# A change to a kernel

A Trainium2 kernel in Tile. Each change is traced through the code before it is run; then its result is given, and at the end why.

## The inputs

From the reference program:

~~~python
D_MODEL = 1024
BATCH = 1
SEQ = 1024
DEPTH = 1
CTX_LEN = 256
GRID_W = 64
D_CONV = 1024
CONV_W = 3
N_HEADS = 8
DK = 64
DV = 128
D_MLSTM = N_HEADS * DV
D_FF = 4 * D_MODEL
CHUNK = 128
N_DIR = 2
N_BRANCH = 2
EPS = 1e-6
STATE_SPLITS = (N_HEADS * DK, D_MLSTM, N_DIR * N_HEADS, N_DIR * N_HEADS)
REST_SPLITS = (N_HEADS * DK, D_MLSTM, D_CONV, D_CONV, D_CONV, N_BRANCH * D_MODEL)
COL_SPLITS = STATE_SPLITS + REST_SPLITS
D_IN = sum(COL_SPLITS)
N_STATE_COLS = sum(STATE_SPLITS)
COL_OFFSETS = tuple(np.cumsum(COL_SPLITS)[:-1].tolist())
STATE_OFFSETS = tuple(np.cumsum(STATE_SPLITS)[:-1].tolist())
F_GATE_OFFSET = N_HEADS * DK + D_MLSTM + N_DIR * N_HEADS
kernel_name = "hybrid_conv_mlstm_prefix_dit"
_drawn_inputs = setup_inputs
def setup_inputs(seed: int = 0) -> dict:
    key = jax.random.key(seed)
    ks = jax.random.split(key, 20)
    def nrm(k, shape, s):
        return jax.random.normal(k, shape, jnp.float32) * s
    b_in = nrm(ks[7], (DEPTH, D_IN), 0.02)
    b_in = b_in.at[:, F_GATE_OFFSET:F_GATE_OFFSET + N_DIR * N_HEADS].add(
        jnp.tile(jnp.linspace(3.0, 6.0, N_HEADS), N_DIR))
    return {
        "x": nrm(ks[0], (BATCH, SEQ, D_MODEL), 1.0),
        "c": nrm(ks[1], (BATCH, D_MODEL), 1.0),
        "ctx": nrm(ks[2], (BATCH, CTX_LEN, D_MODEL), 1.0),
        "c_ctx": nrm(ks[3], (D_MODEL,), 1.0),
        "w_mod": nrm(ks[4], (DEPTH, D_MODEL, 6 * D_MODEL), 0.5 * D_MODEL ** -0.5),
        "b_mod": nrm(ks[5], (DEPTH, 6 * D_MODEL), 0.02),
        "norm1_w": 1.0 + nrm(ks[6], (DEPTH, D_MODEL), 0.02),
        "w_in": nrm(ks[8], (DEPTH, D_MODEL, D_IN), D_MODEL ** -0.5),
        "b_in": b_in,
        "conv_w": nrm(ks[9], (DEPTH, CONV_W, D_CONV), 0.5),
        "mlstm_norm_w": 1.0 + nrm(ks[10], (DEPTH, D_MLSTM), 0.02),
        "w_conv_out": nrm(ks[11], (DEPTH, D_CONV, D_MODEL), D_CONV ** -0.5),
        "w_mlstm_out": nrm(ks[12], (DEPTH, D_MLSTM, D_MODEL), D_MLSTM ** -0.5),
        "w_out": nrm(ks[13], (DEPTH, D_MODEL, D_MODEL), D_MODEL ** -0.5),
        "norm2_w": 1.0 + nrm(ks[14], (DEPTH, D_MODEL), 0.02),
        "w_ff1": nrm(ks[15], (DEPTH, D_MODEL, D_FF), D_MODEL ** -0.5),
        "w_ff2": nrm(ks[16], (DEPTH, D_FF, D_MODEL), D_FF ** -0.5),
        "final_norm_w": 1.0 + nrm(ks[17], (D_MODEL,), 0.02),
    }
def setup_inputs(seed=0):
    import zlib
    import numpy as np
    out = dict(_drawn_inputs(seed))
    spreads = {}
    factors = {'ctx': 24.792,
     'c_ctx': 27.344,
     'norm1_w': 6.798,
     'mlstm_norm_w': 64.0,
     'norm2_w': 48.784,
     'final_norm_w': 8.045,
     'w_mlstm_out': 3.082}
    for name, (base, spread) in spreads.items():
        noise = np.random.default_rng([zlib.crc32(name.encode()), seed]).standard_normal(out[name].shape)
        drawn = base * np.exp(spread * noise) if base else spread * noise
        out[name] = __import__('jax').numpy.asarray(drawn.astype(out[name].dtype))
    for name, factor in factors.items():
        out[name] = (out[name] * factor).astype(out[name].dtype)
    return out
~~~

## The kernel

This version passes the check below. Parts that the changes do not touch are left out, as marked.

~~~python
from contextlib import ExitStack
import concourse.bass as bass
import concourse.tile as tile
from concourse import mybir
from concourse._compat import with_exitstack
F32 = mybir.dt.float32
F32R = mybir.dt.float32r
AF = mybir.ActivationFunctionType
ALU = mybir.AluOpType
PSUM = bass.MemoryType.PSUM
P = 128
D = 1024
KT = 8
T = 1024
TT = 8
NCTX = 2
H = 8
NF = 32
EPS = 1e-6
NPG = 37
NPG2 = 4
PUMP = 1000.0
F32N = (11, 13, 15)
MOD_RATE = 0.16
U_K, U_Q, U_O, U_X, U_GC, U_GB, U_MA, U_MB = 0, 4, 8, 16, 24, 32, 40, 48
NUNIT = 56
COLS = {}
_off = 0
for _name, _n in (("unit_b", NUNIT), ("n1", 8), ("n2", 8), ("mn", 8), ("cw", 24), ("bmod", 48), ("c2", 16)):
    COLS[_name] = (_off, _n)
    _off += _n
NCOL = _off
CST = {}
_off = 0
for _name, _n in (("ident", 128), ("mask", 256), ("ones", 128), ("ident2", 128), ("flip", 128), ("dsel", 128), ("t2", 64), ("tri", 256), ("e", 8), ("sel", 16), ("selt", 128), ("selc", 16), ("selct", 32), ("ec", 2), ("comb", 2)):
    if _name == "ident2":
        NCST0 = _off
    CST[_name] = (_off, _n)
    _off += _n
NCST = _off
@with_exitstack
def tile_block(ctx: ExitStack, tc: tile.TileContext, x, cx, w_mod, w_v0, w_v, w_unit, w_conv, w_mls, w_o, w_f1, w_f2, cols_d, rows_d, cst_d, out):
    nc = tc.nc
    V, A, G, PE, SY = nc.vector, nc.scalar, nc.gpsimd, nc.tensor, nc.sync
    cpool = ctx.enter_context(tc.tile_pool(name="cpool", bufs=1))
    dpool = ctx.enter_context(tc.tile_pool(name="dpool", bufs=1, space=bass.MemoryType.DRAM))
    pg = ctx.enter_context(tc.tile_pool(name="pg", bufs=NPG))
    ws = ctx.enter_context(tc.tile_pool(name="ws", bufs=2))
    def dma(dst, src, pin=True):
        i = SY.dma_start(dst, src)
        if pin:
            tc.keep_in_program_order(i)
    uid = [0]
    def nm(s):
        uid[0] += 1
        return f"{s}_{uid[0]}"
    def page(shape, dt=F32, name="pg"):
        return pg.tile(shape, dt, tag="pg", name=nm(name))
    def half(name):
        return ws.tile([P, 512], F32, tag="half", name=nm(name), bufs=4)
    cols = cpool.tile([P, NCOL], F32, name="cols")
    cst0 = cpool.tile([P, NCST0], F32, name="cst0")
    cst1 = page([P, NCST - NCST0], name="cst1")
    def col(name, i=0, n=1):
        o = COLS[name][0] + i
        return cols[:, o : o + n]
    def C(name):
        o, n = CST[name]
        if o < NCST0:
            return cst0[:, o : o + n]
        return cst1[:, o - NCST0 : o - NCST0 + n]
    ident, flip = C("ident"), C("flip")
    mask = C("mask").rearrange("p (d t) -> p d t", d=2)
    def split(src, hi, lo, eng_hi=None, eng_lo=None, pin=False):
        a = V.tensor_copy(hi, src) if eng_hi is V else A.activation(hi, src, AF.Copy)
        if pin:
            tc.keep_in_program_order(a)
        b = (eng_lo or G).tensor_tensor(lo, src, hi.bitcast(F32), op=ALU.subtract)
        if pin:
            tc.keep_in_program_order(b)
    def load_w_now(src, eng_lo=None, eng_hi=None):
        n = 1024
        st = ws.tile([P, n], F32, tag="wst", name=nm("wst"))
        dma(st, src, pin=False)
        hi = ws.tile([P, n], F32R, tag="whi", name=nm("whi"))
        lo = ws.tile([P, n], F32R, tag="wlo", name=nm("wlo"))
        split(st, hi, lo, eng_hi, eng_lo)
        return hi, lo
    stream, ready = [], []
    def fetch(n=1):
        while stream and len(ready) < n:
            ready.append(load_w_now(*stream.pop(0)))
    def take():
        fetch(1)
        w = ready.pop(0)
        fetch(1)
        return w
    pumps = []
    credit = [0.0]
    def pump_one():
        while pumps:
            try:
                next(pumps[0])
                return
            except StopIteration:
                pumps.pop(0)
    def pump(ns):
        credit[0] += ns
        while credit[0] >= PUMP:
            credit[0] -= PUMP
            pump_one()
    def drain():
        while pumps:
            pump_one()
    dma(cols, cols_d)
    ps_es = ExitStack()
    wm = ps_es.enter_context(tc.tile_pool(name="wm", bufs=2))
    psg = ps_es.enter_context(tc.tile_pool(name="psg", bufs=3, space=PSUM))
    psm = ps_es.enter_context(tc.tile_pool(name="psm", bufs=1, space=PSUM))
    def bank(tag="g"):
        if tag == "g":
            return psg.tile([P, 512], F32, tag="g", name=nm("psg"))
        return psm.tile([P, 512], F32, tag=tag, name=nm("ps" + tag), bufs=2 if tag == "o" else 1)
    sig = cpool.tile([P, 16], F32, name="sig")
    A.activation(sig, col("c2", 0, 16), AF.Sigmoid)
    sil = cpool.tile([P, 8, 2], F32, name="sil")
    V.tensor_tensor(sil, col("c2", 0, 16).rearrange("p (v k) -> p k v", v=2), sig.rearrange("p (v k) -> p k v", v=2), op=ALU.mult)
    silr = cpool.tile([P, 8, 4], F32R, name="silr")
    V.tensor_copy(silr[:, :, 0:2], sil)
    V.tensor_tensor(silr[:, :, 2:4], sil, silr[:, :, 0:2].bitcast(F32), op=ALU.subtract)
    sil4 = cpool.tile([P, 8, 4], F32, name="sil4")
    V.memset(sil4, 0.0)
    V.tensor_copy(sil4[:, :, 0:2], sil)
    eps_c = cpool.tile([P, 1], F32, name="eps_c")
    V.memset(eps_c, EPS)
    xs = {}
    def load_x(t, src):
        xt = page([P, D], name="x")
        dma(xt, src)
        return xt
    def wide(st, eng_hi=None, eng_lo=None):
        hi, lo = page([P, 1024], F32R, "whi"), page([P, 1024], F32R, "wlo")
        split(st, hi, lo, eng_hi, eng_lo, pin=True)
        return hi, lo
    def load_wide(src, **kw):
        st = page([P, 1024], name="wst")
        dma(st, src)
        return wide(st, **kw)
    def load_wide_s(src, **kw):
        st = ws.tile([P, 1024], F32, tag="wst", name=nm("wst"))
        dma(st, src)
        return wide(st, **kw)
    dma(cst0, cst_d[:, :NCST0])
    def rstd_of(xt, scratch):
        ss = ws.tile([P, 1], F32, tag="ss", name=nm("ss"))
        A.activation(scratch, xt, AF.Square, accum_out=ss)
        sd = ws.tile([P, 1], F32, tag="sd", name=nm("sd"))
        A.activation(sd, ss, AF.Sqrt, bias=eps_c, scale=1.0 / D)
        rs = ws.tile([P, 1], F32, tag="rs", name=nm("rs"))
        V.reciprocal(rs, sd)
        return rs
    xT = [page([P, 2, 512], name="xT") for _ in range(4)]
    def hat(t):
        xh = page([P, D], name="xh")
        rs = rstd_of(xs[t], xh)
        V.tensor_scalar(xh, xs[t], rs, None, op0=ALU.mult)
        xs[t] = xh
    def features(tiles, ks, put):
        for k in ks:
            b = bank(("m0", "m1")[k % 2])
            for j, t in enumerate(tiles):
                PE.transpose(b[:, j * P : (j + 1) * P], xs[t][:, k * P : (k + 1) * P], ident)
            put(k, b[:, : len(tiles) * P])
    comb = ws.tile([4, 2], F32, tag="comb", name="comb", bufs=1)
    dma(comb, cst_d[0:4, CST["comb"][0] : CST["comb"][0] + 2])
    mcol = bank("u")
    for n in range(16):
        st, k = divmod(n, KT)
        if k == 0:
            mrow = [bank("o" if st == 0 else "g") for _ in range(2)]
        src = w_mod[k * P : (k + 1) * P, st * D : (st + 1) * D]
        w = page([P, D], name="wmod")
        dma(w, src)
        if n in F32N:
            ops = [(sil4[:, k, :], w)]
        else:
            hi, lo = [ws.tile([P, D], F32R, tag=t_, name=nm(t_)) for t_ in ("whi", "wlo")]
            split(w, hi, lo, eng_lo=V, pin=True)
            ops = [(silr[:, k, :], hi), (silr[:, k, :], lo)]
        for hf in range(2):
            for i, (a, b) in enumerate(ops):
                PE.matmul(mrow[hf][0:4, :], a, b[:, hf * 512 : hf * 512 + 512], start=k == 0 and i == 0, stop=k == KT - 1 and i == len(ops) - 1)
        if n < 4:
            xs[n] = load_x(n, x[n * P : (n + 1) * P, :])
            hat(n)
        if 5 <= n < 13:
            features(range(0, 4), [n - 5], lambda k, b: A.copy(xT[k // 2][:, k % 2, :], b))
        if n == 10:
            wk0 = load_wide_s(w_unit[U_K], eng_lo=V)
        if n == 13:
            wq0 = load_wide_s(w_unit[U_Q], eng_lo=V)
        if k == KT - 1:
            for hf in range(2):
                r = half("mrow")[0:4, :]
                (A.copy if hf else V.tensor_copy)(r, mrow[hf][0:4, :])
                for i in range(4):
                    o = st * 16 + hf * 8 + i * 2
                    PE.matmul(mcol[:, o : o + 2], r[:, i * P : (i + 1) * P], comb, start=True, stop=True)
    for t in range(4, 8):
        xs[t] = load_x(t, x[t * P : (t + 1) * P, :])
    mcs = mcol[:, 0:32].rearrange("p (s k v) -> p v s k", s=2, v=2)
    mod1 = cpool.tile([P, 2, 2, 8], F32, name="mod1")
    for v in range(2):
        V.tensor_tensor(mod1[:, v], mcs[:, v], col("bmod", 0, 16).rearrange("p (s k) -> p s k", s=2), op=ALU.add)
        V.scalar_tensor_tensor(mod1[:, v, 1], mod1[:, v, 1], 1.0, col("n1", 0, 8), op0=ALU.add, op1=ALU.mult)
    hh_ = [page([P, T], F32R, "hh") for _ in range(KT)]
    hl_ = [page([P, T], F32R, "hl") for _ in range(KT)]
    def modulate_split(src, hi, lo, sh, sc, i, keep=None):
        n = src.free_size()
        tmp = keep if keep is not None else half("mtmp")[:, :n]
        V.tensor_scalar(tmp, src, sc, sh, op0=ALU.mult, op1=ALU.add)
        if hi is not None:
            A.activation(hi, tmp, AF.Copy)
            (G if i % 2 else V).tensor_tensor(lo, tmp, hi.bitcast(F32), op=ALU.subtract)
    def mod_x(k, src, g):
        sl = slice(g * 512, g * 512 + 512)
        modulate_split(src, hh_[k][:, sl], hl_[k][:, sl], mod1[:, 0, 0, k : k + 1], mod1[:, 0, 1, k : k + 1], k)
    for k in range(KT):
        mod_x(k, xT[k // 2][:, k % 2, :], 0)
    hch = [page([P, 1024], F32R, "hch") for _ in range(2)]
    hcl = [page([P, 1024], F32R, "hcl") for _ in range(2)]
    def cs_(k):
        return slice((k % 4) * 256, (k % 4) * 256 + 256)
    PASS = ((0, 0), (0, 1), (1, 0))
    def gemm_unit(w, act, rate=1.0):
        o = [bank(), bank()]
        for hf in range(2):
            for k in range(KT):
                for i, (a, b) in enumerate(PASS):
                    PE.matmul(o[hf], w[a][:, k * P : (k + 1) * P], act[b][k][:, hf * 512 : hf * 512 + 512], start=k == 0 and i == 0, stop=k == KT - 1 and i == 2)
                pump(650 * rate)
        return o
    hT = (hh_, hl_)
    def gemm_half(w, act, hf, o):
        for k in range(KT):
            for i, (a, b) in enumerate(PASS):
                for w_, o_ in zip(w, o):
                    PE.matmul(o_, w_[a][:, k * P : (k + 1) * P], act[b][k][:, hf * 512 : hf * 512 + 512], start=k == 0 and i == 0, stop=k == KT - 1 and i == 2)
    kb8 = cpool.tile([P, 4], F32, name="kb8")
    V.tensor_scalar(kb8, col("unit_b", U_K, 4), 0.125, None, op0=ALU.mult)
    def evac_k(p, kT, o, hf):
        A.activation(kT[:, hf * 512 : hf * 512 + 512], o, AF.Identity, bias=kb8[:, p : p + 1], scale=0.125)
    def evac_q(p, q2, o, hf):
        for hh in range(2):
            for dd in range(2):
                A.activation(
                    q2[hf][dd * 64 : dd * 64 + 64, hh, :], o[hh * 64 : hh * 64 + 64, :],
                    AF.Identity, bias=col("unit_b", U_Q + p)[hh * 64 : hh * 64 + 64, :],
                )
    for p in range(1, 4):
        stream += [(w_v[p - 1, :, 0:1024],), (w_v[p - 1, :, 1024:2048], V), (w_unit[U_K + p],), (w_unit[U_Q + p],)]
    stream += [(w_unit[U_O + h],) for h in range(H)]
    for n in range(KT):
        stream += [(w_unit[U_MB + n],), (w_mls[n],)]
    for j in range(KT):
        stream += [(w_unit[U_X + j],), (w_unit[U_GC + j],), (w_unit[U_GB + j],)]
    for n in range(KT):
        stream += [(w_unit[U_MA + n],), (w_conv[n],)]
    for _ in range(2):
        stream += [(w_o[hf, q], V if q % 2 else G) for hf in range(2) for q in range(4)]
    stream += [(w_f1[f],) for f in range(2, NF)]
    gb = wm.tile([P, 32], F32, name="gb", bufs=1)
    dma(gb, rows_d[0:1, 1024:1056].to_broadcast([P, 32]))
    gz = wm.tile([P, 2, 160], F32, tag="e", name="gz")
    def begin_v(p):
        n = 288 if p == 0 else 256
        kper = 3 if p == 0 else 4
        vb = wm.tile([P, 256], F32, tag="vb", name=nm("vb"), bufs=1)
        dma(vb, rows_d[0:1, p * 256 : p * 256 + 256].to_broadcast([P, 256]), pin=p == 0)
        wts = {}
        for i0 in range(0, KT, kper):
            kn = min(kper, KT - i0)
            if p == 0:
                st = ws.tile([P, 1024], F32, tag="wst", name=nm("v0s"))[:, : kper * n].rearrange("p (k n) -> p k n", n=n)
                dma(st[:, :kn, :], w_v0[:, i0 : i0 + kn, :])
                hi, lo = [ws.tile([P, kper, n], F32R, tag=t_, name=nm(t_)) if i0 < 2 * kper else page([P, kper, n], F32R, t_) for t_ in ("whi", "wlo")]
                split(st[:, :kn, :], hi[:, :kn, :], lo[:, :kn, :], eng_lo=V, pin=True)
            else:
                if i0 == 0:
                    fetch(2)
                hi, lo = ready.pop(0)
                hi = hi.rearrange("p (k n) -> p k n", n=256)
                lo = lo.rearrange("p (k n) -> p k n", n=256)
            for k in range(kn):
                wts[i0 + k] = (hi[:, k, :], lo[:, k, :])
        va = [page([P, 2, 4, 129], name="va") for _ in range(2)]
        vc = wm.tile([P, 2, 2, 129], F32, tag="vc", name=nm("vc"), bufs=1)
        for t_ in va:
            tc.keep_in_program_order(G.memset(t_[:, :, :, 128:129], 1.0))
        G.memset(vc[:, :, :, 128:129], 1.0)
        return va, vc, vb, wts, n
    def chunk_v(p, c, vs):
        va, vc, vb, wts, n = vs
        o = bank()
        for k in range(KT):
            if c < 8:
                acts = [hT[i][k][:, c * P : (c + 1) * P] for i in range(2)]
            else:
                cc = (k % 4) * 256 + (c - 8) * P
                acts = [(hch, hcl)[i][k // 4][:, cc : cc + P] for i in range(2)]
            for i, (a, b) in enumerate(((0, 0), (0, 1), (1, 0))):
                PE.matmul(o[:, :n], acts[a], wts[k][b], start=k == 0 and i == 0, stop=k == KT - 1 and i == 2)
            if k % 4 == 3:
                pump(1300)
        dst = va[c // 4][:, :, c % 4, 0:128] if c < 8 else vc[:, :, c - 8, 0:128]
        V.tensor_tensor(dst, o[:, 0:256].rearrange("p (h v) -> p h v", h=2), vb.rearrange("p (h v) -> p h v", h=2), op=ALU.add)
        if p == 0:
            for i in range(2):
                gd_ = (gz[:, i, 0:128].rearrange("p (d c h) -> p d c h", d=2, c=8)[:, :, c] if c < 8 else gz[:, i, 128:160].rearrange("p (d c h) -> p d c h", d=2, c=2)[:, :, c - 8])
                s_ = slice(i * 16, i * 16 + 16)
                V.tensor_tensor(gd_, o[:, 256 + i * 16 : 272 + i * 16].rearrange("p (d h) -> p d h", d=2), gb[:, s_].rearrange("p (d h) -> p d h", d=2), op=ALU.add)
    def proj_v(p):
        vs = begin_v(p)
        for c in (8, 9, 0, 1, 2, 3, 4, 5, 6, 7):
            chunk_v(p, c, vs)
            if c == 5:
                fetch(1)
        return vs[:2]
    def proj_k(p):
        w = take() if p else wk0
        kT = page([P, T], name="kT") if p else kT0
        if p:
            o = gemm_unit(w, hT)
            for hf in range(2):
                evac_k(p, kT, o[hf], hf)
        kcT = wm.tile([P, 256], F32, tag="kcT", name=nm("kcT"), bufs=1)
        o = bank()
        for k in range(KT):
            for i, (a, b) in enumerate(PASS):
                PE.matmul(o[:, :256], w[a][:, k * P : (k + 1) * P], (hch, hcl)[b][k // 4][:, cs_(k)], start=k == 0 and i == 0, stop=k == KT - 1 and i == 2)
        pump(2600)
        A.activation(kcT, o[:, :256], AF.Identity, bias=kb8[:, p : p + 1], scale=0.125)
        return kT, kcT
    def proj_q(p):
        q2 = [page([P, 2, 512], name="q2") for _ in range(2)]
        o = gemm_unit(take(), hT)
        for hf in range(2):
            evac_q(p, q2, o[hf], hf)
        return q2
    gt = {n_: cpool.tile([P, 160 if n_ == "a" else 128], F32, name="gt_" + n_) for n_ in ("a", "wk", "gd")}
    ga = gt["a"]
    gv = {n_: t_[:, 0:128].rearrange("p (d c h) -> p d c h", d=2, c=8) for n_, t_ in gt.items()}
    wkc = cpool.tile([P, 2, 2, 8], F32, name="wkc")
    md = cpool.tile([P, 8, 8], F32, name="md")
    hsT = [None] * H
    nmd = dpool.tile([2, P, P], F32, name="nmd")
    nmv = nmd.rearrange("i (d c h) t -> i d c h t", d=2, c=8)
    def gates():
        IF = cst1[:, 0:256]
# ... lines 360 to 363 left out
        def small(n):
            i = next(i for i in range(3) if used[i] + n <= 1024)
            used[i] += n
            return sm[i][:, used[i] - n : used[i]]
        gi, f = gz[:, 0], gz[:, 1]
        u, v, r, rc, lf = [small(160) for _ in range(5)]
        A.activation(u, f, AF.Abs)
        A.activation(u, u, AF.Exp, scale=-1.0)
        V.tensor_scalar(v, u, 1.0, None, op0=ALU.add)
        V.tensor_scalar(r, v, -1.0, None, op0=ALU.add)
        V.tensor_tensor(r, u, r, op=ALU.subtract)
        V.reciprocal(rc, v)
        V.tensor_tensor(r, r, rc, op=ALU.mult)
        A.activation(v, v, AF.Ln)
        V.tensor_tensor(r, r, v, op=ALU.add)
        V.scalar_tensor_tensor(lf, f, 0.0, r, op0=ALU.min, op1=ALU.subtract)
        yield
        o = bank("u")
        for d in range(2):
            PE.matmul(o[:, d * 64 : d * 64 + 64], tri[:, d], lf[:, d * 64 : d * 64 + 64], start=True, stop=True)
            b0 = 128 + d * 16
            PE.matmul(o[:, b0 : b0 + 16], tri[:, d], lf[:, b0 : b0 + 16], start=True, stop=False)
            here, there = (8, 0) if d == 0 else (0, 8)
            PE.matmul(o[:, b0 + here : b0 + here + 8], ones, lf[:, b0 + there : b0 + there + 8], start=False, stop=True)
        o2 = bank("m0")
        PE.matmul(o2[:, 0:2], lf[:, 0:128], ones[:, 0:2], start=True, stop=True)
        PE.matmul(o2[0:32, 2:4], lf[:, 128:160], ones[:, 0:2], start=True, stop=True)
        V.tensor_tensor(ga, gi, o[:, 0:160], op=ALU.subtract)
        bt = small(128)
        V.tensor_copy(bt, o[:, 0:128])
        bl = small(1)
        V.tensor_copy(bl, o2[:, 0:1])
        ec = small(3)
        V.tensor_copy(ec[0:32, 2:3], o2[0:32, 2:3])
        yield
        o = bank("m1")
        PE.matmul(o[:, 0:256], ga[:, 0:128], IF, start=True, stop=True)
        PE.matmul(o[0:32, 256:384], ga[:, 128:160], ident, start=True, stop=True)
        mx, cm = small(1), small(1)
        V.tensor_reduce(mx, o[:, 0:128], axis=mybir.AxisListType.X, op=ALU.max)
        V.tensor_reduce(cm[0:32], o[0:32, 256:384], axis=mybir.AxisListType.X, op=ALU.max)
        eb = small(16)
        V.tensor_scalar(eb[:, 0:8], E, mx, None, op0=ALU.mult)
        V.tensor_scalar(eb[:, 8:16], E, bl, None, op0=ALU.mult)
        V.tensor_scalar(ec[0:32, 0:2], C("ec")[0:32], cm[0:32], None, op0=ALU.mult)
        at = small(128)
        for d in range(2):
            rows = slice(d * 64, d * 64 + 64)
            ar = o[rows, d * 128 : d * 128 + 128]
            V.tensor_copy(at[rows], ar)
            V.tensor_tensor_scan(at[rows], at[rows], at[rows], -3.0e38, op0=ALU.max, op1=ALU.max)
        yield
        o = bank("u")
        PE.matmul(o[0:16, 0:16], C("sel"), eb, start=True, stop=True)
        PE.matmul(o[0:16, 16:19], C("selc")[0:32], ec[0:32], start=True, stop=True)
        al = small(19)
        V.tensor_copy(al[0:16], o[0:16, 0:19])
        m0, nmul, mp, dg = small(1), small(1), small(9), small(32)
        V.tensor_reduce(m0[0:16], al[0:16, 16:18], axis=mybir.AxisListType.X, op=ALU.max)
        V.tensor_scalar(nmul[0:16], m0[0:16], 0.0, -1.0, op0=ALU.max, op1=ALU.mult)
        V.scalar_tensor_tensor(mp[0:16, 0:1], m0[0:16], 0.0, al[0:16, 18:19], op0=ALU.max, op1=ALU.add)
        V.tensor_tensor_scan(mp[0:16, 1:9], al[0:16, 0:8], al[0:16, 8:16], mp[0:16, 0:1], op0=ALU.max, op1=ALU.add)
        V.tensor_scalar(dg[0:16], C("selct")[0:16], nmul[0:16], None, op0=ALU.mult)
        yield
        o = bank("m0")
        PE.matmul(o[:, 0:8], C("selt")[0:16], mp[0:16, 0:8], start=True, stop=True)
        PE.matmul(o[:, 8:40], ones[0:16], dg[0:16], start=True, stop=True)
        sel, mpr, ne, dec = small(8), small(1), small(1), small(1)
        V.tensor_tensor(sel, o[:, 0:8], E, op=ALU.mult)
        V.tensor_reduce(mpr, sel, axis=mybir.AxisListType.X, op=ALU.add)
        q, dg2 = small(128), small(128)
        V.tensor_scalar(q, at, mpr, -1.0, op0=ALU.max, op1=ALU.mult)
        V.tensor_scalar(ne, mx, mpr, -1.0, op0=ALU.max, op1=ALU.mult)
        V.tensor_scalar(dg2, ident, ne, None, op0=ALU.mult)
        A.activation(dec, mpr, AF.Exp, bias=ne)
        wk_ = wkc.rearrange("p d c h -> p (d c h)")
        V.tensor_tensor(wk_, ga[:, 128:160], o[:, 8:40], op=ALU.add)
        A.activation(wk_, wk_, AF.Exp)
        yield
        o = bank("m1")
        PE.transpose(o[:, 128:256], q, ident)
        PE.matmul(o[:, 0:128], ones, dg2, start=True, stop=True)
        ts, td, nmr = small(128), small(64), small(256).rearrange("p (i t) -> p i t", i=2)
        V.tensor_copy(ts, o[:, 128:256])
        V.tensor_scalar(td, C("t2"), dec, None, op0=ALU.mult)
        V.tensor_tensor(gt["wk"], ga[:, 0:128], o[:, 0:128], op=ALU.add)
        A.activation(gt["wk"], gt["wk"], AF.Exp)
        gd = gt["gd"]
        V.tensor_tensor(gd[:, 0:64], ts[:, 0:64], bt[:, 0:64], op=ALU.subtract)
        V.tensor_copy(nmr[0:64, 0], q[0:64])
        yield
        o = bank("u")
        PE.matmul(o[:, 0:128], ts, flip, start=True, stop=True)
        PE.matmul(o[:, 128:192], flip, ts[:, 64:128], start=True, stop=True)
        PE.matmul(o[:, 192:256], C("dsel"), td, start=True, stop=True)
        V.tensor_copy(nmr[64:128, 0], o[64:128, 0:128])
        A.activation(nmr[:, 1], nmr[:, 0], AF.Exp, bias=mpr)
        dma(nmd.rearrange("i r t -> r i t"), nmr, pin=False)
        V.tensor_copy(md.rearrange("p c h -> p (c h)"), o[:, 192:256])
        V.tensor_tensor(gd[:, 64:128], o[:, 128:192], bt[:, 64:128], op=ALU.subtract)
        A.activation(gd, gd, AF.Exp)
        yield
    wqz = [wm.tile([P, 2, 2, 128], F32, name=f"wqz{i}", bufs=1) for i in range(2)]
    for t_ in wqz:
        G.memset(t_, 0.0)
    def mlstm(p, va, vc, kT, kcT, q2):
        h0 = 2 * p
        cs = [page([P, 2, 4, 129], name="cs") for _ in range(2)]
        def C_(t, c):
            return t[c // 4][:, :, c % 4, :]
        def weighted_k(src, wk):
            kt_ = bank("u")
            PE.transpose(kt_[:, 0:128], src, ident)
            kw = wm.tile([P, 2, 2, 64], F32, tag="kw", name=nm("kw"))
            V.tensor_tensor(
                kw, kt_[:, 0:128].rearrange("p (h k) -> p h k", h=2)[:, :, None, :].to_broadcast([P, 2, 2, 64]),
                wk.rearrange("p d h -> p h d")[:, :, :, None].to_broadcast([P, 2, 2, 64]), op=ALU.mult)
            return kw.rearrange("p h d k -> p h (d k)")
        kwc = [weighted_k(kcT[:, c * P : (c + 1) * P], wkc[:, :, c, h0 : h0 + 2]) for c in range(2)]
        kw = weighted_k(kT[:, 0:P], gv["wk"][:, :, 0, h0 : h0 + 2])
        uo = bank("o")
        for hh in range(2):
            for c in range(2):
                PE.matmul(uo[:, hh * 129 : hh * 129 + 129], kwc[c][:, hh], vc[:, hh, c, :], start=c == 0, stop=c == 1)
        uv = uo[:, 0:258].rearrange("p (h v) -> p h v", h=2)
        V.tensor_copy(C_(cs, 0)[0:64], uv[0:64])
        V.tensor_copy(C_(cs, 7)[64:128], uv[64:128])
        yield
        us = [page([P, 2, 4, 129], name="us") for _ in range(2)]
        for c in range(8):
            kn = weighted_k(kT[:, (c + 1) * P : (c + 2) * P], gv["wk"][:, :, c + 1, h0 : h0 + 2]) if c < 7 else None
            uo = bank("o")
            for hh in range(2):
                PE.matmul(uo[:, hh * 129 : hh * 129 + 129], kw[:, hh], va[c // 4][:, hh, c % 4, :], start=True, stop=True)
            A.copy(C_(us, c), uo[:, 0:258].rearrange("p (h v) -> p h v", h=2))
            kw = kn
            yield
        def prep(c):
            e = wm.tile([P, 2, 2, 128], F32, tag="e", name=nm("e"))
            dma(e, nmv[0, :, c, h0 : h0 + 2, :].unsqueeze(0).to_broadcast([P, 2, 2, 128]), pin=False)
            w = wm.tile([P, 2, 128], F32, tag="w", name=nm("w"))
            for d in range(2):
                dma(w[d * 64 : d * 64 + 64], nmv[1, d : d + 1, c, h0 : h0 + 2, :].to_broadcast([64, 2, 128]), pin=False)
            for hh in range(2):
                for d in range(2):
                    V.scalar_tensor_tensor(e[:, d, hh], e[:, d, hh], gv["a"][:, d, c, h0 + hh : h0 + hh + 1], mask[:, d], op0=ALU.add, op1=ALU.min)
            A.activation(e, e, AF.Exp)
            wz = wqz[c % 2]
            for d in range(2):
                ds_ = slice(d * 64, d * 64 + 64)
                G.tensor_tensor(wz[ds_, :, d, :], w[ds_], q2[c // 4][ds_, :, (c % 4) * P : (c % 4) * P + P], op=ALU.mult)
            return e, wz
        def scores(c, e):
            sd = []
            for hh in range(2):
                lo_ = slice(hh * 64, hh * 64 + 64)
                mt = bank(("m0", "m1")[hh])
                PE.matmul(mt[:, 0:128], kT[lo_, c * P : (c + 1) * P], q2[c // 4][lo_, hh, (c % 4) * P : (c % 4) * P + P], start=True, stop=True)
                sdt = wm.tile([P, 2, 128], F32, tag="sdt", name=nm("sdt"), bufs=3)
                V.tensor_tensor(sdt, mt[:, None, 0:128].to_broadcast([P, 2, 128]), e[:, :, hh], op=ALU.mult)
                sd.append(sdt)
            return sd
        pr = [prep(0), prep(1)]
        for j in range(7):
            n = 7 - j
            for hh in range(2):
                h = h0 + hh
                V.scalar_tensor_tensor(C_(cs, j + 1)[0:64, hh], C_(cs, j)[0:64, hh], md[0:64, j, h : h + 1], C_(us, j)[0:64, hh], op0=ALU.mult, op1=ALU.add)
                V.scalar_tensor_tensor(C_(cs, n - 1)[64:128, hh], C_(cs, n)[64:128, hh], md[64:128, n, h : h + 1], C_(us, n)[64:128, hh], op0=ALU.mult, op1=ALU.add)
        yield
        sd = scores(0, pr[0][0])
        hs = [page([P, 8, 128], name="hs") for _ in range(2)]
        ssq = wm.tile([P, 2, 8], F32, tag="ssq", name=nm("ssq"), bufs=2)
        for c in range(8):
            wz = pr[c][1]
            yield
            ots = []
            for hh in range(2):
                ot = bank("o")
                for d in range(2):
                    os_ = ot[:, d * 129 : d * 129 + 129]
                    PE.matmul(os_, sd[hh][:, d], va[c // 4][:, hh, c % 4, :], start=True, stop=False)
                    PE.matmul(os_, wz[:, hh, d, :], C_(cs, c)[:, hh], start=False, stop=True)
                ots.append(ot)
            if c < 7:
                sd = scores(c + 1, pr[c + 1][0])
            if c < 6:
                pr.append(prep(c + 2))
            for hh in range(2):
                o2 = ots[hh][:, 0:258].rearrange("p (d v) -> p d v", d=2)
                dn = wm.tile([P, 2], F32, tag="dn", name=nm("dn"))
                A.activation(dn, o2[:, :, 128], AF.Abs)
                V.tensor_tensor(dn, dn, gv["gd"][:, :, c, h0 + hh], op=ALU.max)
                rcp = wm.tile([P, 2], F32, tag="rcp", name=nm("rcp"))
                V.reciprocal(rcp, dn)
                n0 = wm.tile([P, 128], F32, tag="n0", name=nm("n0"))
                A.activation(n0, o2[:, 0, 0:128], AF.Copy, scale=rcp[:, 0:1])
                V.scalar_tensor_tensor(hs[hh][:, c, :], o2[:, 1, 0:128], rcp[:, 1:2], n0, op0=ALU.mult, op1=ALU.add)
                A.activation(n0, hs[hh][:, c, :], AF.Square, accum_out=ssq[:, hh, c : c + 1])
            yield
        A.activation(ssq, ssq, AF.Sqrt, bias=eps_c, scale=1.0 / 128)
        V.reciprocal(ssq, ssq)
        for hh in range(2):
            h = h0 + hh
            hT_ = hs[hh].rearrange("p c v -> p (c v)")
            for c0 in range(0, 8, 4):
                for c in range(c0, c0 + 4):
                    G.tensor_scalar(hs[hh][:, c, :], hs[hh][:, c, :], ssq[:, hh, c : c + 1], None, op0=ALU.mult) if c % 2 else A.activation(hs[hh][:, c, :], hs[hh][:, c, :], AF.Copy, scale=ssq[:, hh, c : c + 1])
                yield
                b = bank("u")
                for c in range(c0, c0 + 4):
                    PE.transpose(b[:, (c - c0) * P : (c - c0 + 1) * P], hs[hh][:, c, :], ident)
                A.activation(hT_[:, c0 * P : c0 * P + 512], b, AF.Copy, scale=col("mn", h))
                if c0:
                    hsT[h] = hT_
    kT0 = page([P, T], name="kT")
    q20 = [page([P, 2, 512], name="q2") for _ in range(2)]
    vs0 = begin_v(0)
    dma(cst1, cst_d[:, NCST0:])
    for hf in range(2):
        if hf:
            for t in range(4, 8):
                hat(t)
            features(range(4, 8), range(KT), lambda k, b: mod_x(k, b, 1))
            for t in range(NCTX):
                xs[8 + t] = load_x(8 + t, cx[t * P : (t + 1) * P, :])
        o = [bank(), bank()]
        gemm_half((wk0, wq0), hT, hf, o)
        evac_k(0, kT0, o[0], hf)
        evac_q(0, q20, o[1], hf)
        for c in range(4 * hf, 4 * hf + 4):
            chunk_v(0, c, vs0)
    for t in range(8, 10):
        hat(t)
    features(range(8, 10), range(KT), lambda k, b: modulate_split(b, hch[k // 4][:, cs_(k)], hcl[k // 4][:, cs_(k)], mod1[:, 1, 0, k : k + 1], mod1[:, 1, 1, k : k + 1], k))
    chunk_v(0, 8, vs0)
    chunk_v(0, 9, vs0)
    pumps.append(gates())
    kT, kcT = proj_k(0)
    pumps.append(mlstm(0, *vs0[:2], kT, kcT, q20))
    for p in range(1, 4):
        va, vc = proj_v(p)
        kT, kcT = proj_k(p)
        q2 = proj_q(p)
        pumps.append(mlstm(p, va, vc, kT, kcT, q2))
    def evac2(o, f):
        for hf in range(2):
            f(o[hf], slice(hf * 512, hf * 512 + 512))
    Bh, Bl = [], []
    def o_unit(h):
        o = gemm_unit(take(), hT)
        while hsT[h] is None:
            pump_one()
        hi, lo = page([P, T], F32R, "Bh"), page([P, T], F32R, "Bl")
        def f(b, s):
            sg = half("sg")
            A.activation(sg, b, AF.Sigmoid, bias=col("unit_b", U_O + h))
            V.tensor_tensor(sg, sg, hsT[h][:, s], op=ALU.mult)
            split(sg, hi[:, s], lo[:, s], eng_lo=V)
        evac2(o, f)
        Bh.append(hi)
# ... lines 625 to 628 left out
    B = (Bh, Bl)
    ps_es.close()
    psg = ctx.enter_context(tc.tile_pool(name="psg2", bufs=8, space=PSUM))
    pg2 = ctx.enter_context(tc.tile_pool(name="pg2", bufs=NPG2))
    def page2(shape, dt=F32, name="pg2"):
        return pg2.tile(shape, dt, tag="pg2", name=nm(name))
    def gated(mu, act, n, f, rate=0.0):
        om = gemm_unit(take(), hT, rate)
        sg = [half("sg") for _ in range(2)]
        for hf in range(2):
            A.activation(sg[hf], om[hf], AF.Sigmoid, bias=col("unit_b", mu + n))
        oy = gemm_unit(take(), act, rate)
        for hf in range(2):
            f(oy[hf], sg[hf], slice(hf * 512, hf * 512 + 512))
    m2 = cpool.tile([P, 4, 8], F32, name="m2")
    def mod_rest():
        for s in range(4):
            acc = page([P, D], name="macc")
            for k in range(KT):
                st = pg2.tile([P, D], F32, tag="mst", name=nm("mst"), bufs=1)
                dma(st, w_mod[k * P : (k + 1) * P, (s + 2) * D : (s + 3) * D], pin=False)
                if k == 0:
                    V.tensor_scalar(acc, st, sil[:, k, 0:1], None, op0=ALU.mult)
                else:
                    V.scalar_tensor_tensor(acc, st, sil[:, k, 0:1], acc, op0=ALU.mult, op1=ALU.add)
                yield
            yield
            yield
            b = bank()
            for k in range(KT):
                PE.matmul(b[:, 2 * k : 2 * k + 2], acc[:, k * P : (k + 1) * P], C("ones")[:, 0:2], start=True, stop=True)
            V.tensor_tensor(m2[:, s], b[:, 0:16].rearrange("p (k v) -> p k v", v=2)[:, :, 0], col("bmod", 16 + 8 * s, 8), op=ALU.add)
        V.scalar_tensor_tensor(m2[:, 2], m2[:, 2], 1.0, col("n2", 0, 8), op0=ALU.add, op1=ALU.mult)
    def grow(s):
        g = page([P, D], name="grow")
        for hf in range(2):
            b = bank()
            for k in range(4):
                PE.transpose(b[:, k * P : (k + 1) * P], m2[:, s, 4 * hf + k : 4 * hf + k + 1].to_broadcast([P, P]), ident)
            A.copy(g[:, hf * 512 : hf * 512 + 512], b)
        return g
    pumps.append(mod_rest())
    t2 = []
    for n in range(KT):
        t = page2([P, T], name="t2") if n < NPG2 else page([P, T], name="t2")
        gated(U_MB, B, n, lambda b, sg, s: V.tensor_tensor(t[:, s], b, sg, op=ALU.mult), MOD_RATE)
        t2.append(t)
    Ah, Al, Af = [], [], []
    def split_a():
        hi, lo = page([P, T], F32R, "Ah"), page([P, T], F32R, "Al")
        split(Af.pop(0), hi, lo)
        Ah.append(hi)
        Al.append(lo)
    for j in range(KT):
        o = gemm_unit(take(), hT, MOD_RATE)
        xin = page([P, T], name="xin")
        evac2(o, lambda b, s: A.activation(xin[:, s], b, AF.Identity, bias=col("unit_b", U_X + j)))
        o = gemm_unit(take(), hT, MOD_RATE)
        evac2(o, lambda b, s: V.scalar_tensor_tensor(xin[:, s], b, col("unit_b", U_GC + j), xin[:, s], op0=ALU.add, op1=ALU.mult))
        a = page([P, T], name="cva")
        V.tensor_scalar(a, xin, col("cw", 8 + j), None, op0=ALU.mult)
        av = a.rearrange("p (r t) -> p r t", t=64)
        uv = xin.rearrange("p (r t) -> p r t", t=64)
        V.scalar_tensor_tensor(av[:, :, 1:64], uv[:, :, 0:63], col("cw", j), av[:, :, 1:64], op0=ALU.mult, op1=ALU.add)
        V.scalar_tensor_tensor(av[:, :, 0:63], uv[:, :, 1:64], col("cw", 16 + j), av[:, :, 0:63], op0=ALU.mult, op1=ALU.add)
        o = gemm_unit(take(), hT, MOD_RATE)
        evac2(o, lambda b, s: V.scalar_tensor_tensor(a[:, s], b, col("unit_b", U_GB + j), a[:, s], op0=ALU.add, op1=ALU.mult))
        Af.append(a)
        if j < 4:
# ... lines 698 to 701 left out
    for n in range(KT):
        def f(b, sg, s):
            V.tensor_tensor(sg, b, sg, op=ALU.mult)
            G.tensor_tensor(t2[n][:, s], t2[n][:, s], sg, op=ALU.add)
        gated(U_MA, (Ah, Al), n, f)
    Mh, Ml = [], []
    for n in range(KT):
        hi, lo = page([P, T], F32R, "Mh"), page([P, T], F32R, "Ml")
        split(t2[n], hi, lo, eng_lo=V if n % 2 else G)
        Mh.append(hi)
        Ml.append(lo)
# ... lines 713 to 734 left out
    def norm2(tg):
        hats = []
        for t in range(4 * tg, 4 * tg + 4):
            xh = page([P, D], name="xh")
            rs = rstd_of(x1[t], xh)
            V.tensor_scalar(xh, x1[t], rs, None, op0=ALU.mult)
            hats.append(xh)
        return hats
    def h2_features(tg, hats):
        sl = slice(tg * 512, tg * 512 + 512)
        for k in range(KT):
            b = bank()
            for j, xh in enumerate(hats):
                PE.transpose(b[:, j * P : (j + 1) * P], xh[:, k * P : (k + 1) * P], ident)
            if tg == 0:
                modulate_split(b, None, None, m2[:, 1, k : k + 1], m2[:, 2, k : k + 1], k, keep=h2f[k // 2][:, k % 2, :])
            else:
                modulate_split(b, h2h[k][:, sl], h2l[k][:, sl], m2[:, 1, k : k + 1], m2[:, 2, k : k + 1], k)
    def load_x1(tg):
        for t in range(4 * tg, 4 * tg + 4):
            x1[t] = page2([P, D], name="x1") if t < NPG2 else page([P, D], name="x1")
            dma(x1[t], x[t * P : (t + 1) * P, :])
# ... lines 757 to 769 left out
    NB = 4
# ... lines 771 to 775 left out
        def relu2(f, b, hf):
            s = slice(hf * 512, hf * 512 + 512)
            r = half("relu")
            A.activation(r, b, AF.Relu)
            A.activation(r, r, AF.Square)
            split(r, fh[f][:, s], fl[f][:, s], eng_hi=V, eng_lo=V)
        def load_w2(f):
            w2.append(load_wide_s(w_f2[(blk * NB + f) * P : (blk * NB + f + 1) * P, :]))
# ... lines 784 to 824 left out
    def units(w):
        k, n = w.shape
        return np.ascontiguousarray(w.reshape(KT, P, n // P, P).transpose(2, 1, 0, 3).reshape(n // P, P, KT * P))
    def colv(v):
        return v.reshape(-1, P).T
# ... lines 830 to 862 left out
    def rows128(a):
        return np.concatenate([a, np.zeros((P - a.shape[0], a.shape[1]))], axis=0)
# ... lines 865 to 881 left out
def kernel(**inputs):
# ... lines 883 to 889 left out
    for name, a in _layout({k: _np.asarray(v) for k, v in inputs.items()}).items():
        arrays[f"in_{name}_dram"] = a
        args.append(nc.dram_tensor(f"in_{name}_dram", a.shape, _mybir.dt.from_np(a.dtype), kind="ExternalInput").ap())
    args.append(nc.dram_tensor("out_0_dram", (T, D), F32, kind="ExternalOutput").ap())
# ... lines 894 to 898 left out
~~~

## The check

Each version is built for the chip and then run in the instruction-level simulator with its race detector on. The run must end, and the outputs must be finite and agree with the reference within bounds. A version can fail by a data race, a semaphore race, a deadlock, NaN or inf, wrong values, a read of memory that it has not written, or a refusal by the build. The simulator fills memory that was never written with NaN and refuses most reads of bytes that still belong to an earlier tile. Tile gives a tile its slot at its first write; tiles of one tag take their slots in the order in which the code first writes them, while other ready work may be reordered; a deadlock over slots is found when the kernel is built.

## Change 1, to the kernel above

~~~diff
--- before.py
+++ after.py
@@ -19,7 +19,7 @@
 EPS = 1e-6
 NPG = 37
 NPG2 = 4
-PUMP = 1000.0
+PUMP = 800.0
 F32N = (11, 13, 15)
 MOD_RATE = 0.16
 U_K, U_Q, U_O, U_X, U_GC, U_GB, U_MA, U_MB = 0, 4, 8, 16, 24, 32, 40, 48
@@ -271,7 +271,7 @@
     stream += [(w_f1[f],) for f in range(2, NF)]
     gb = wm.tile([P, 32], F32, name="gb", bufs=1)
     dma(gb, rows_d[0:1, 1024:1056].to_broadcast([P, 32]))
-    gz = wm.tile([P, 2, 160], F32, tag="e", name="gz")
+    gz = wm.tile([P, 2, 160], F32, tag="e", name="gz", bufs=3)
     def begin_v(p):
         n = 288 if p == 0 else 256
         kper = 3 if p == 0 else 4
@@ -333,7 +333,7 @@
             o = gemm_unit(w, hT)
             for hf in range(2):
                 evac_k(p, kT, o[hf], hf)
-        kcT = wm.tile([P, 256], F32, tag="kcT", name=nm("kcT"), bufs=1)
+        kcT = half("kcT")[:, 0:256]
         o = bank()
         for k in range(KT):
             for i, (a, b) in enumerate(PASS):
@@ -499,7 +499,7 @@
             kw = kn
             yield
         def prep(c):
-            e = wm.tile([P, 2, 2, 128], F32, tag="e", name=nm("e"))
+            e = wm.tile([P, 2, 2, 128], F32, tag="e", name=nm("e"), bufs=3)
             dma(e, nmv[0, :, c, h0 : h0 + 2, :].unsqueeze(0).to_broadcast([P, 2, 2, 128]), pin=False)
             w = wm.tile([P, 2, 128], F32, tag="w", name=nm("w"))
             for d in range(2):
@@ -552,14 +552,15 @@
             for hh in range(2):
                 o2 = ots[hh][:, 0:258].rearrange("p (d v) -> p d v", d=2)
                 dn = wm.tile([P, 2], F32, tag="dn", name=nm("dn"))
-                A.activation(dn, o2[:, :, 128], AF.Abs)
+                V.scalar_tensor_tensor(dn, o2[:, :, 128], -1.0, o2[:, :, 128], op0=ALU.mult, op1=ALU.max)
                 V.tensor_tensor(dn, dn, gv["gd"][:, :, c, h0 + hh], op=ALU.max)
                 rcp = wm.tile([P, 2], F32, tag="rcp", name=nm("rcp"))
                 V.reciprocal(rcp, dn)
-                n0 = wm.tile([P, 128], F32, tag="n0", name=nm("n0"))
-                A.activation(n0, o2[:, 0, 0:128], AF.Copy, scale=rcp[:, 0:1])
-                V.scalar_tensor_tensor(hs[hh][:, c, :], o2[:, 1, 0:128], rcp[:, 1:2], n0, op0=ALU.mult, op1=ALU.add)
-                A.activation(n0, hs[hh][:, c, :], AF.Square, accum_out=ssq[:, hh, c : c + 1])
+                hc = hs[hh][:, c, :]
+                A.activation(hc, o2[:, 0, 0:128], AF.Copy, scale=rcp[:, 0:1])
+                V.scalar_tensor_tensor(hc, o2[:, 1, 0:128], rcp[:, 1:2], hc, op0=ALU.mult, op1=ALU.add)
+                sq = wm.tile([P, 128], F32, tag="sq", name=nm("sq"), bufs=1)
+                A.activation(sq, hc, AF.Square, accum_out=ssq[:, hh, c : c + 1])
             yield
         A.activation(ssq, ssq, AF.Sqrt, bias=eps_c, scale=1.0 / 128)
         V.reciprocal(ssq, ssq)
~~~

### Trace

1. The hunks, in order.
 - `PUMP` goes from 1000.0 to 800.0, so generator steps are issued more often between GEMM groups.
 - `gz` moves to `bufs=3` under tag "e" of `wm`.
 - `kcT` moves from its own one-slot tag in `wm` to `half("kcT")[:, 0:256]`, which is tag "half" of `ws` with four slots of 2048 bytes.
 - `e` in `prep` gets `bufs=3`.
 - The denominator `dn` is formed by a VectorE `scalar_tensor_tensor` on `o2[:, :, 128]` instead of a ScalarE `Abs`. The `n0` tile is dropped: its copy goes straight to `hc = hs[hh][:, c, :]`, and the square goes to a new one-slot tile `sq`.

2. Does the faster pump issue a step before its inputs exist in program order? `mlstm(p, ...)` is appended only after `proj_v`, `proj_k` and `proj_q` have returned. `gates()` is appended before `mlstm(0)`, and `pump_one` runs `pumps[0]` to exhaustion before going on. So `gt`, `wkc`, `md` and `nmd` are written earlier in program order than any read. One trip of p gives `proj_v` 20 × 1300 = 26000, `proj_k` 8 × 2 × 650 + 2600 = 13000 and `proj_q` 10400, together 49400. That is 49 steps before and about 61 after. `mlstm` has 1 + 8 + 1 + 16 + 4 = 30 yields, so each generator still ends within the following p.

3. Can the faster pump run the 37 pages out? Take p = 3 while `mlstm(2)` runs. `hh_` and `hl_` hold 16, `hch` and `hcl` 4, `cst1` 1 and four earlier heads 4, making 25. `va`, `kT` and `q2` of p = 2 add 5, the new `va` 2, `cs` and `us` 4: 36. `us` has its last read in the state loop before `hs` is first written, so two go out as two come in and the count stays at 36. `kT` of p = 3 makes 37. The two `q2` pages need `mlstm(2)` to release pages. With 800 it gets 32 steps inside `proj_v(3)` against 26, so releases come sooner in program order. No new slot cycle shows.

4. Does `kcT` in tag "half" block a later user? Its reader is the first `mlstm` step, `weighted_k(kcT[:, c * P : (c + 1) * P], ...)`. The earlier "half" users, `mrow` and `mtmp`, are read at once. After `proj_k(3)` come the `sg` tiles of `o_unit`. Each `gemm_unit` pumps 10400, or 13 steps, so `mlstm(3)` issues its `kcT` reads before the first `sg` is written. For p = 1, 2 and 3 the reader of the previous `kcT` is likewise traced during `proj_v`. The view is 256 columns of the 512, all written by `A.activation(kcT, o[:, :256], ...)`. This closes.

5. Tag "e" with three slots: both `gz` and `e` state `bufs=3`, so they agree. The first `prep` calls come after `gates()` has ended, so `gz` has no later reader. `pr` keeps tiles alive by name, but `e` of chunk c is last read in `scores(c, ...)`. At c = 0, `scores(1)` is traced before `prep(2)`; at c = 5, `scores(6)` comes before `prep(7)`; at c = 6 and 7 there is no `prep`. Two slots sufficed and three only let the next DMA start earlier. `wqz[c % 2]` is fixed storage: `prep(c + 2)` writes it after the matmuls of chunk c in program order, so Tile tracks that write after read.

6. Space. Per partition, `pg` is 37 × 4128 = 152736, because `[2, 4, 129]` is the largest page. `ws` is 4 × 2048 + 6 × 4096 + 192 + 32 = 32992. `cpool` is `cols` 672, `cst0` 2048, and the small tiles 2624: 5344. `wm` after the change: `gb` 128, `e` 6144, `vb` 1024, `vc` 2080 padded, `wqz` 4096, `kw` 2048, `w` 2048, `sdt` 3072, `ssq` 128, `dn` 64, `rcp` 64, `sq` 512, together 21408. The sum is 212480, against about 208 KiB, leaving 512 bytes. The change is +2048 − 1024 − 1024 + 512 = +512. It fits, narrowly.

7. The `hc` chain. ScalarE writes `hc`, VectorE reads it as `in1` and writes it at identical addresses, then ScalarE reads it for the square. Each pair is a tracked dependency, and an elementwise in-place operand with equal access patterns reads each element before replacing it. Input 0 is PSUM and input 1 is SBUF, so one PSUM input only. `sq` is scratch whose values nobody reads; `ssq[:, hh, c : c + 1]` gets its 16 columns over c = 0..7 as before.

8. The new `dn` line: `V.scalar_tensor_tensor(dn, o2[:, :, 128], -1.0, o2[:, :, 128], op0=ALU.mult, op1=ALU.max)`. Arithmetically max(−x, x) is |x|. Where do the two inputs live? `o2 = ots[hh][:, 0:258].rearrange(...)`, and `ots` holds `bank("o")`, a PSUM tile. Both tensor inputs of this one instruction are therefore in PSUM, and neither is a `[P, 1]` pointer scalar: each is `[P, 2]` with a step of 129. The Trainium skill, on the PSUM page, says a VectorE instruction may take at most one tensor input from PSUM, and that the chip reads a second as zeros without an error.

9. Is there an exemption? The rule's exceptions are pointer scalars and the match-value pairs, and this is neither. The other printed VectorE lines that read PSUM, such as `V.tensor_tensor(sdt, mt..., e[:, :, hh])` and `V.tensor_tensor(ga, gi, o[:, 0:160])`, pair PSUM with SBUF. The replaced `A.activation(dn, ..., AF.Abs)` had one input. If the instruction were let through with zeros, `dn` would be max(−x, 0): a positive denominator would be lost and the floor `gd` used, which alters the ratio of the two directions in `hs`, so the later normalisation does not cancel it.

10. Weighing. Pump rate, `kcT`, `e`, `sq` and the 512-byte margin all close. The operand fault in the `dn` line is present on every schedule and on all 64 trips (4 p, 8 c, 2 hh). It breaks an operand rule visible from the memory spaces alone, so a refusal at construction would be met first. If no check stands there, wrong values follow. The forecast is a refusal of the two-PSUM-input instruction, with wrong values as the next possibility.

Verdict before the run: the build refuses it (chance of passing: 15 in 100).

### Result

The version was refused by the build.

~~~text
AssertionError: scalar_tensor_tensor: in0 and in1 cannot both be in PSUM; an instruction reads at most one non-scalar input from PSUM (copy one to SBUF first)
  line 314, in chunk_v: pump(1300)
  line 111, in pump: pump_one()
  line 103, in pump_one: next(pumps[0])
  line 555, in mlstm: V.scalar_tensor_tensor(dn, o2[:, :, 128], -1.0, o2[:, :, 128], op0=ALU.mult, op1=ALU.max)
~~~

## Trying a fix

Step 8 already found this fault: at line 555 `scalar_tensor_tensor` takes `o2[:, :, 128]`, a view of `bank("o")` in PSUM, as both in0 and in1. Folding `gd` in first lets each instruction pair PSUM with SBUF, and keeps the absolute value on VectorE.

~~~diff
--- before.py
+++ after.py
@@ -553,6 +553,6 @@
                 o2 = ots[hh][:, 0:258].rearrange("p (d v) -> p d v", d=2)
                 dn = wm.tile([P, 2], F32, tag="dn", name=nm("dn"))
-                V.scalar_tensor_tensor(dn, o2[:, :, 128], -1.0, o2[:, :, 128], op0=ALU.mult, op1=ALU.max)
-                V.tensor_tensor(dn, dn, gv["gd"][:, :, c, h0 + hh], op=ALU.max)
+                V.tensor_tensor(dn, o2[:, :, 128], gv["gd"][:, :, c, h0 + hh], op=ALU.max)
+                V.scalar_tensor_tensor(dn, o2[:, :, 128], -1.0, dn, op0=ALU.mult, op1=ALU.max)
                 rcp = wm.tile([P, 2], F32, tag="rcp", name=nm("rcp"))
                 V.reciprocal(rcp, dn)
~~~

The two lines give max(-x, max(x, gd)), which equals max(|x|, gd), with one PSUM input each. `dn` is read and rewritten at identical addresses, and no tile or instruction is added, so space is that of the change. The refusal came while the code was being traced, so a space or slot fault could still hide behind it: counting `m2`, the margin of step 6 shrinks by 128 bytes. That still fits, and passing is likely. Chance of passing: 86 in 100.

The patched version passed the check.

The run confirms the repair under the check; the patched version was not run on a chip. The patch cures the fault: each of the two VectorE instructions now has one PSUM input, and the absolute value stays off ScalarE. It gives up no part of the change, and no other printed place shows the slip. The pump rate, `kcT`, "e" and `sq` passed only together, so none is proven alone.

## Why change 1 failed

A VectorE instruction may take at most one tensor input from PSUM, and one view used twice counts as two. The rule is in the build's message and on the Trainium skill's PSUM page. Before the change the lines were safe: `A.activation(dn, o2[:, :, 128], AF.Abs)` had a single input, and the `max` after it read two SBUF operands.

On a chip. The build refuses this version, so no program exists and nothing reaches a chip.

The trace in hindsight. Step 8 decided it, by tracing `o2` to `bank("o")` and counting two PSUM tensor inputs; step 9 ruled out the exemptions.

Step 6 is false at "the small tiles 2624: 5344": the padded `cpool` tiles come to 2752, because `m2` (128 bytes) was left out. `cpool` is then 5472, the sum 212608, and the margin 128 bytes smaller, so "leaving 512 bytes" and step 10's "512-byte margin" fall too. That sum also rests on left-out lines holding no further tiles.

Step 2's "each generator still ends within the following p" fails for `mlstm(3)`, which has no following p and is finished in `o_unit`.

Step 3's count is too high. It holds a page for `cst1` while `mlstm(2)` runs, but no printed line reads `cst1` after `gates()` has ended, so its page is likely free by then. "`kT` of p = 3 makes 37" also fails at 800: `mlstm(2)` needs 31 resumes for its 30 yields, and the 32 steps in `proj_v(3)` end it in program order before that `kT` is written.

The patched version keeps every other line of the change, so its pass bears out the conclusion of steps 2 to 7 that the rest of the change fits and does no harm under the check. It does not bear out the counts corrected above.

To carry over. For any VectorE instruction with two tensor inputs, such as one that replaces a ScalarE single-input step, trace each tensor input to its pool and allow at most one from PSUM; the same PSUM view used twice counts as two, while a pointer scalar, the inputs of the match-value pairs and the output do not count.
